# A change to a kernel

A Trainium2 kernel in Tile. Each change is traced through the code before it is run; then its result is given, and at the end why.

## The inputs

From the reference program:

~~~python
D_MODEL = 1024
BATCH = 1
SEQ = 512
DEPTH = 2
GRID_W = 64
CTX_LEN = 256
EPS = 1e-6
N_HEADS = 8
HEAD_DIM = 64
V_DIM = 2 * HEAD_DIM
QK_W = N_HEADS * 2 * HEAD_DIM
ATTN_W = N_HEADS * V_DIM
ROPE_HALF = HEAD_DIM // 2
ROPE_BASE = 10000.0
Q_BLOCK = 128
POOL_SIZES = (2, 4, 8, 16)
N_POOL_GROUPS = 4
POOL_W = D_MODEL
POOL_G = POOL_W // N_POOL_GROUPS
CONV_W = D_MODEL
CONV_K = 3
N_BRANCH = 3
N_MOD = 6
N_KEYS = 128
N_EXPERTS = N_KEYS * N_KEYS
PEER_HEADS = 8
PEER_TOPK = 16
PEER_QDIM = 256
PEER_HALF = PEER_QDIM // 2
PEER_CHUNK = 128
Q_OFF = 0
K_OFF = Q_OFF + QK_W
V_OFF = K_OFF + QK_W
POOL_OFF = V_OFF + ATTN_W
CIN_OFF = POOL_OFF + POOL_W
CB_OFF = CIN_OFF + CONV_W
CC_OFF = CB_OFF + CONV_W
GATE_OFF = CC_OFF + CONV_W
IN_W = GATE_OFF + N_BRANCH * D_MODEL
kernel_name = "hybrid_diffattn_pool_shortconv_peer_dit"
_drawn_inputs = setup_inputs
def setup_inputs(seed: int = 0) -> dict:
    key = jax.random.key(seed)
    ks = jax.random.split(key, 22)
    f32 = jnp.float32
    L = DEPTH
    D = D_MODEL
    def nrm(k, shape, scale):
        return jax.random.normal(k, shape, f32) * scale
    def gain(k, shape):
        return 1.0 + 0.05 * jax.random.normal(k, shape, f32)
    return {
        "x": nrm(ks[0], (BATCH, SEQ, D), 1.0),
        "c": nrm(ks[1], (BATCH, D), 1.0),
        "ctx": nrm(ks[2], (BATCH, CTX_LEN, D), 1.0),
        "c_ctx": nrm(ks[3], (D,), 1.0),
        "norm1_g": gain(ks[4], (L, D)),
        "norm2_g": gain(ks[5], (L, D)),
        "w_mod": nrm(ks[6], (L, D, N_MOD * D), 0.5 * D ** -0.5),
        "b_mod": nrm(ks[7], (L, N_MOD * D), 0.02),
        "w_in": nrm(ks[8], (L, D, IN_W), D ** -0.5),
        "q_norm_g": gain(ks[9], (L, HEAD_DIM)),
        "k_norm_g": gain(ks[10], (L, HEAD_DIM)),
        "lam_vecs": nrm(ks[11], (L, 4, HEAD_DIM), 0.1),
        "attn_norm_g": gain(ks[12], (L, V_DIM)),
        "pool_w": nrm(ks[13], (L, N_POOL_GROUPS, POOL_G, POOL_G), POOL_G ** -0.5),
        "pool_scale": gain(ks[14], (L, POOL_W)),
        "conv_w": nrm(ks[15], (L, CONV_K, CONV_W), CONV_K ** -0.5),
        "conv_out_w": nrm(ks[16], (L, CONV_W, D), CONV_W ** -0.5),
        "w_out": nrm(ks[17], (L, D, D), D ** -0.5),
        "peer_wq": nrm(ks[18], (L, D, PEER_HEADS * PEER_QDIM), D ** -0.5),
        "peer_keys": nrm(ks[19], (L, PEER_HEADS, 2, N_KEYS, PEER_HALF), PEER_HALF ** -0.5),
        "peer_u": nrm(ks[20], (L, N_EXPERTS, D), D ** -0.5),
        "peer_v": nrm(ks[21], (L, N_EXPERTS, D), PEER_HEADS ** -0.5),
    }
def setup_inputs(seed=0):
    import zlib
    import numpy as np
    out = dict(_drawn_inputs(seed))
    spreads = {}
    factors = {'norm2_g': 2.794,
     'q_norm_g': 7.742,
     'k_norm_g': 7.627,
     'lam_vecs': 3.848,
     'attn_norm_g': 5.159,
     'pool_scale': 4.116}
    for name, (base, spread) in spreads.items():
        noise = np.random.default_rng([zlib.crc32(name.encode()), seed]).standard_normal(out[name].shape)
        drawn = base * np.exp(spread * noise) if base else spread * noise
        out[name] = __import__('jax').numpy.asarray(drawn.astype(out[name].dtype))
    for name, factor in factors.items():
        out[name] = (out[name] * factor).astype(out[name].dtype)
    return out
~~~

## The kernel

This version passes the check below. Parts that the changes do not touch are left out, as marked.

~~~python
import math
from contextlib import ExitStack, contextmanager
import numpy as np
import concourse.bass as bass
import concourse.bacc as bacc
import concourse.tile as tile
from concourse import mybir
from concourse.bass_utils import run_bass_kernel_spmd
from concourse.masks import make_identity
import concourse._compat as _compat
def _warn_once_fixed(msg, *args, **kwargs):
    kwargs.pop("level", None)
_compat.warn_once_per_call_stack = _warn_once_fixed
_compat.log.warn_once_per_call_stack = _warn_once_fixed
F32 = mybir.dt.float32
F32R = mybir.dt.float32r
F16 = mybir.dt.float16
BF = mybir.dt.bfloat16
I32 = mybir.dt.int32
U32 = mybir.dt.uint32
AF = mybir.ActivationFunctionType
OP = mybir.AluOpType
AX = mybir.AxisListType
PSUM = bass.MemoryType.PSUM
P = 128
D = 1024
KT = D // P
NX, NC, NT = 512, 256, 768
DEPTH = 2
EPS = 1e-6
NH = 8
HD = 64
POOLS = (2, 4, 8, 16)
XT = NX // P
CT = NC // P
TT = XT + CT
NEG = -3.0e38
C_G1, C_G2, C_BM, C_CW, C_PS, C_AG, C_C = 0, 16, 32, 128, 176, 192, 194
N_COLS = 210
R_QG, R_KG, R_LV = 0, 64, 128
CTX = {"schedule_with_timeline_sim": True}
GS = float(2 ** 15)
class Stream:
    def __init__(self, o, n, i):
        self.o, self.n, self.i = o, n, i
        self.t0, self.nt = o // P, n // P
        self.h = self.l = None
    def sub(self, k, t):
        return self.h[:, k, t * P:(t + 1) * P], self.l[:, k, t * P:(t + 1) * P]
class Net:
    def __init__(self, tc, a, out, dbg=None):
        self.tc, self.nc, self.a, self.out, self.dbg = tc, tc.nc, a, out, dbg or {}
    @contextmanager
    def prio(self, shift):
        tc = self.tc
        p0 = tc.cur_priority
        tc.cur_priority = max(0, p0 + shift)
        base = tc.cur_priority
        yield
        tc.cur_priority = p0 + (tc.cur_priority - base)
    def pool(self, es, name, bufs=1, space=None, side=None):
        kw = {"space": space} if space is not None else {}
        if side is not None:
            kw["side"] = side
        return es.enter_context(self.tc.tile_pool(name=name, bufs=bufs, reuse_waits="tile", **kw))
    def split(self, hi, lo, src):
        self.nc.scalar.activation(hi, src, AF.Copy)
        self.nc.vector.tensor_tensor(lo, src, hi.bitcast(F32), op=OP.subtract)
    def mm3(self, ps, lh, ll, rh, rl, start, stop):
        mm = self.nc.tensor.matmul
        mm(ps, lh, rh, start=start, stop=False)
        mm(ps, lh, rl, start=False, stop=False)
        mm(ps, ll, rh, start=False, stop=stop)
    def rsqrt_small(self, pool, x, shape, tag):
        v = self.nc.vector
        y = pool.tile(shape, F32, tag=tag + "y", name=tag + "y")
        t = pool.tile(shape, F32, tag=tag + "t", name=tag + "t")
        v.tensor_scalar(t.bitcast(I32), x.bitcast(I32), 1, None, op0=OP.arith_shift_right)
        v.tensor_scalar(y.bitcast(I32), t.bitcast(I32), -1.0, float(0x5F3759DF), op0=OP.mult, op1=OP.add)
        for _ in range(3):
            v.tensor_tensor(t, y, y, op=OP.mult)
            v.scalar_tensor_tensor(t, t, -0.5, x, op0=OP.mult, op1=OP.mult)
            v.scalar_tensor_tensor(y, t, 1.5, y, op0=OP.add, op1=OP.mult)
        return y
    def rsqrt_wide(self, pool, src, scale, shape, tag):
        nc = self.nc
        m = pool.tile(shape, F32, tag=tag + "m", name=tag + "m")
        y = pool.tile(shape, F32, tag=tag + "y", name=tag + "y")
        t = pool.tile(shape, F32, tag=tag + "t", name=tag + "t")
        nc.scalar.activation(y, src, AF.Abs_reciprocal_sqrt, scale=scale, bias=self.eps[:shape[0]])
        nc.vector.tensor_scalar(m, src, -0.5 * scale, -0.5 * EPS, op0=OP.mult, op1=OP.add)
        nc.vector.tensor_tensor(t, y, y, op=OP.mult)
        nc.vector.tensor_tensor(t, t, m, op=OP.mult)
        nc.vector.scalar_tensor_tensor(y, t, 1.5, y, op0=OP.add, op1=OP.mult)
        return y
    def load_w(self, src, kts, cols):
        hi, lo = [], []
        step = min(4, kts)
        for k0 in range(0, kts, step):
            raw = self.wpool.tile([P, step, cols], F32, tag="wraw", name="wraw", bufs=3)
            self.nc.sync.dma_start(raw, src[:, k0 * cols:(k0 + step) * cols].rearrange("p (k c) -> p k c", c=cols))
            h = self.wpool.tile([P, step, cols], F32R, tag="whi", name="whi", bufs=self.wbufs)
            lw = self.wpool.tile([P, step, cols], F32R, tag="wlo", name="wlo", bufs=self.wbufs)
# ... lines 104 to 108 left out
    def sub(self, w, cb):
        return [x[:, cb * P:(cb + 1) * P] for x in w[0]], [x[:, cb * P:(cb + 1) * P] for x in w[1]]
    def proj_t(self, pp, w, streams, kts=KT, tag="mm"):
        res = []
        for s in streams:
            ps = pp.tile([P, s.n], F32, tag=tag, name="mm")
            for k in range(kts):
                self.mm3(ps, w[0][k], w[1][k], s.h[:, k], s.l[:, k], k == 0, k == kts - 1)
            res.append((ps, s))
        return res
    def col(self, base, l, per, j):
        c = base + per * l + j
        return self.cols[:, c:c + 1]
    def consts(self, cp):
        nc, a = self.nc, self.a
        self.ident = cp.tile([P, P], F32, name="ident")
        make_identity(nc, self.ident)
        self.identr = cp.tile([P, P], F32R, name="identr")
        nc.scalar.activation(self.identr, self.ident, AF.Copy)
        self.ones = cp.tile([P, P], F32, name="ones")
        nc.vector.memset(self.ones, 1.0)
        self.eps = cp.tile([P, 1], F32, name="eps")
        nc.vector.memset(self.eps, EPS)
        self.cols = cp.tile([P, N_COLS], F32, name="cols")
        nc.sync.dma_start(self.cols, a["cols"])
        self.csil = cp.tile([P, KT, 2], F32, name="csil")
        nc.scalar.activation(self.csil.rearrange("p a b -> p (a b)"), self.cols[:, C_C:C_C + 16], AF.Silu)
        self.edge = cp.tile([P, 4, 16], F32, name="edge")
        nc.sync.dma_start(self.edge.rearrange("p a b -> p (a b)"), a["edge"])
        self.modT = [cp.tile([P, 48, 2], F32, name=f"modT{l}") for l in range(DEPTH)]
        self.neglam = [cp.tile([P, 1], F32, name=f"nlam{l}") for l in range(DEPTH)]
        self.agc = [cp.tile([P, 1], F32, name=f"agc{l}") for l in range(DEPTH)]
        self.a1 = [cp.tile([P, KT, 2], F32, name=f"a1_{l}") for l in range(DEPTH)]
        self.a2 = [cp.tile([P, KT, 2], F32, name=f"a2_{l}") for l in range(DEPTH)]
    def rotary(self, l, pool):
        nc, a = self.nc, self.a
        lam_init = 0.8 - 0.6 * math.exp(-0.3 * l)
        rows = pool.tile([P, 384], F32, name="rows")
        r = a["rows"]
        nc.sync.dma_start(rows, bass.AP(tensor=r.tensor, offset=r.offset + 384 * l, ap=[[0, P], [1, 384]]))
        cs = pool.tile([P, XT, 2, 32], F32, name="cs")
        nc.sync.dma_start(cs.rearrange("p a b c -> p (a b c)"), a["rope"])
        lv = rows[:, R_LV:R_LV + 256].rearrange("p (a b) -> p a b", b=HD)
        pr = pool.tile([P, 2, HD], F32, name="pr")
        nc.vector.tensor_tensor(pr, lv[:, 0::2], lv[:, 1::2], op=OP.mult)
        sm = pool.tile([P, 2], F32, name="lsm")
        nc.vector.tensor_reduce(sm, pr, axis=AX.X, op=OP.add)
        nc.scalar.activation(sm, sm, AF.Exp)
        df = pool.tile([P, 1], F32, name="ldf")
# ... lines 158 to 160 left out
        rc = pool.tile([P, 2, XT, HD], F32, name="rc")
        rs = pool.tile([P, 2, XT, HD], F32, name="rs")
# ... lines 163 to 171 left out
    def modulation(self, l, parts, mp, pp):
        nc, a = self.nc, self.a
        for s in parts:
            row = mp.tile([P, 512], F32, name="mrow", bufs=1)
            nc.gpsimd.memset(row, 0.0)
            ps = pp.tile([P, 512], F32, tag="mm", name="mps")
            for kh in range(4):
                ws = []
                for g in range(4):
                    w = mp.tile([P, 2, 512], F32, name="mw", bufs=self.mbufs)
# ... lines 182 to 190 left out
            pt = pp.tile([P, 4, P], F32, tag="mm", name="mpt")
# ... lines 192 to 203 left out
    def norm(self, l, s, h, ag, mi, name, nat=None, between=None, side=None):
        nc = self.nc
        n = s.n
        with ExitStack() as es:
            np_ = self.pool(es, "nrm" + name, side=side)
            pp = self.pool(es, "nrmp" + name, space=PSUM, side=side)
            ps = pp.tile([P, n], F32, name="nps")
            for k in range(KT):
                sq = np_.tile([P, n], F32, name="nsq", bufs=2)
# ... lines 213 to 217 left out
            if nat is not None:
                rows, q0 = nat
                nrow = np_.tile([P, n // P - q0, D], F32, name="nrow")
            for k in range(KT):
                t = np_.tile([P, n], F32, name="nt", bufs=2)
# ... lines 223 to 226 left out
                if nat is not None:
                    f = np_.tile([P, n - q0 * P], F32, name="nfull", bufs=2)
                    nc.scalar.activation(f, t[:, q0 * P:], AF.Identity, bias=b)
                    tr = pp.tile([P, n - q0 * P], F32, name="ntr", bufs=2)
# ... lines 231 to 235 left out
    def qkv(self, l, streams, kinds):
        nc, a = self.nc, self.a
        with ExitStack() as es:
# ... lines 239 to 242 left out
            for hp in range(NH // 2):
                for kind in kinds:
                    w = self.load_w(a["w_in"][l, {"q": 0, "k": 4, "v": 8}[kind] + hp], KT, 256)
                    for s in streams:
                        if l == DEPTH - 1 and s.i and kind == "q":
                            continue
                        for u in range(s.nt // 2):
                            ps = pm.tile([P, 2, 256], F32, tag="mm", name="qk")
# ... lines 251 to 254 left out
                            if kind == "v":
                                vh = ap_.tile([P, 2, 2, P], F32R, tag="vh", name="vh")
                                vl = ap_.tile([P, 2, 2, P], F32R, tag="vl", name="vl")
# ... lines 258 to 266 left out
    def qk_tile(self, l, ap_, pt_, i, hp, s, u, ps, rot):
# ... lines 268 to 270 left out
        sq = ap_.tile([P, 8, HD], F32, tag="qt", name="sq")
        nc.scalar.activation(sq, psg, AF.Square)
        ss = ap_.tile([P, 8], F32, tag="ss", name="ss")
# ... lines 274 to 276 left out
        y = ap_.tile([P, 8, HD], F32, tag="qy", name="qy")
        nc.vector.tensor_tensor(y, psg, r[:, :, None].to_broadcast([P, 8, HD]), op=OP.mult)
        z = ap_.tile([P, 8, HD], F32, tag="qz", name="qz")
        y4 = y.rearrange("p (t g) c -> p t g c", t=2)
        z4 = z.rearrange("p (t g) c -> p t g c", t=2)
        if s.i == 0:
            t1 = ap_.tile([P, 8, HD], F32, tag="qt", name="qt")
# ... lines 284 to 294 left out
        st = ap_.tile([P, 2, 2, 2 * P], F32R, tag="st", name="st")
        if i == 0:
            zz = ap_.tile([P, 4, 4, HD], F32R, tag="zz", name="zz")
# ... lines 298 to 302 left out
        else:
            zz = ap_.tile([P, 8, 2, HD], F32R, tag="zz", name="kk")
            kl = ap_.tile([P, 8, HD], F32R, tag="kl_", name="kl_")
# ... lines 306 to 308 left out
        for t in range(2):
            tr = pt_.tile([P, 4, P], F32R, tag="tr", name="tr")
# ... lines 311 to 316 left out
        if i == 1:
            sl = ap_.tile([P, 2, 2 * P], F32R, tag="sl", name="sl")
            tr = pt_.tile([P, 4, P], F32R, tag="tr", name="tr")
# ... lines 320 to 325 left out
    def attend(self, l, es, parts, side=None):
# ... lines 327 to 331 left out
        for s, k0, nk in parts:
            qs, ks = slice(s.o, s.o + s.n), slice(k0 * P, (k0 + nk) * P)
            for h in range(NH):
                q = ap_.tile([P, 2, s.n], F32R, tag="hq", name="hq")
                nc.gpsimd.dma_start(q, self.qd[l][h][:, :, qs])
                k = ap_.tile([P, 2, nk * P], F32R, tag="hk", name="hk")
                nc.gpsimd.dma_start(k, self.kd[l][h][:, :, ks])
                kl = ap_.tile([P, nk * P], F32R, tag="hkl", name="hkl")
                nc.gpsimd.dma_start(kl, self.ld[l][h][:, ks])
                v = [ap_.tile([P, nk, P], F32R, tag=f"hv{x}", name=f"hv{x}") for x in range(2)]
# ... lines 342 to 344 left out
    def head(self, l, ap_, pss, pt_, q, k, kl, v, h, s, nk):
        nc, nq = self.nc, s.nt
        A = []
        for qt in range(nq):
            qc = qt * P
            at = ap_.tile([P, nk * P], F32, tag="a", name="at", bufs=6)
            A.append(at)
            for i in range(2):
                sc = pss.tile([P, nk * P], F32, tag="sc", name="sc")
# ... lines 354 to 359 left out
                mx = ap_.tile([P, 1], F32, tag="mx", name="mx", bufs=4)
                nc.vector.tensor_reduce(mx, sc, axis=AX.X, op=OP.max)
                nc.vector.tensor_scalar(mx, mx, -(HD ** -0.5), None, op0=OP.mult)
                p_ = ap_.tile([P, nk * P], F32, tag="p", name="p", bufs=2)
                sm = ap_.tile([P, 1], F32, tag="smx", name="smx", bufs=4)
                nc.scalar.activation(p_, sc, AF.Exp, bias=mx, scale=HD ** -0.5, accum_out=sm)
                rc = ap_.tile([P, 1], F32, tag="rcx", name="rcx", bufs=4)
# ... lines 367 to 372 left out
        po = pt_.tile([P, nq * P], F32, tag="po", name="po")
        for kt in range(nk):
            tr = pt_.tile([P, nq * P], F32, tag="tr", name="tr2")
            for qt in range(nq):
                nc.tensor.transpose(tr[:, qt * P:(qt + 1) * P], A[qt][:, kt * P:(kt + 1) * P], self.ident)
            th = ap_.tile([P, nq * P], F32R, tag="th", name="th", bufs=2)
            tl = ap_.tile([P, nq * P], F32R, tag="tl", name="tl", bufs=2)
            self.split(th, tl, tr)
            self.mm3(po, v[0][:, kt], v[1][:, kt], th, tl, kt == 0, kt == nk - 1)
        ot = ap_.tile([P, nq * P], F32, tag="ot", name="ot", bufs=2)
        nc.scalar.activation(ot, po, AF.Copy)
        nc.scalar.dma_start(self.od[l][h * P:(h + 1) * P, s.o:s.o + s.n], ot)
    def attn_gate(self, l, s, pp):
        nc, a = self.nc, self.a
        with ExitStack() as es:
            gp = self.pool(es, f"rg{l}{s.i}", 2)
            sel = gp.tile([P, NH, NH], F32, name="sel", bufs=1)
# ... lines 390 to 392 left out
            selb = gp.tile([NH, NH, P], F32, name="selb", bufs=1)
            nc.vector.tensor_copy(selb, self.ident[:NH, :NH][:, :, None].to_broadcast([NH, NH, P]))
            o = gp.tile([P, NH, s.n], F32, name="ol", bufs=1)
            ss = pp.tile([P, s.n], F32, tag="mm", name="hss")[:NH]
            for j in range(NH):
                nc.sync.dma_start(o[:, j], self.od[l][j * P:(j + 1) * P, s.o:s.o + s.n])
                t = gp.tile([P, s.n], F32, tag="osq", name="osq")
                nc.scalar.activation(t, o[:, j], AF.Square)
                nc.tensor.matmul(ss, sel[:, j], t, start=j == 0, stop=j == NH - 1)
            R = self.rsqrt_wide(gp, ss, 1.0 / P, [NH, s.n], "hr")
            for c in range(4):
                w = self.load_w(a["w_in"][l, 28 + c], KT, 256)
                for cb in range(2):
                    j = 2 * c + cb
                    ps = self.proj_t(pp, self.sub(w, cb), [s])[0][0]
                    g = gp.tile([P, s.n], F32, tag="rg", name="rg")
                    nc.scalar.activation(g, ps, AF.Sigmoid)
                    q = gp.tile([P, s.n], F32, tag="rq", name="rq")
                    nc.sync.dma_start(q, self.pd[l][j * P:(j + 1) * P, s.o:s.o + s.n])
                    rb = pp.tile([P, s.n], F32, tag="mm", name="hrb")
# ... lines 413 to 417 left out
    def pooling(self, l, streams, pp):
        nc, a = self.nc, self.a
        with ExitStack() as es:
            bp = self.pool(es, f"pl{l}{streams[0].i}", 2)
            for gi, win in enumerate(POOLS):
                lo_, hi_ = win // 2, win - 1 - win // 2
                w = self.load_w(a["w_in"][l, 12 + gi], KT, 256)
                Q = []
                for s in streams:
                    q = Stream(s.o, s.n, s.i)
                    q.h = bp.tile([P, 2, s.n], F32R, tag=f"ph{s.i}", name="ph", bufs=1)
                    q.l = bp.tile([P, 2, s.n], F32R, tag=f"pl{s.i}", name="pl", bufs=1)
                    Q.append(q)
                for cb in range(2):
                    for (ps, s), q in zip(self.proj_t(pp, self.sub(w, cb), streams), Q):
                        m = s.n
                        u = bp.tile([P, m + 16], F32, tag="pu", name="pu")
# ... lines 435 to 438 left out
                        while step < win:
                            ln -= step
                            c2 = bp.tile([P, m + 16], F32, tag="ps", name="psum2", bufs=3)
# ... lines 442 to 448 left out
                        d = bp.tile([P, m], F32, tag="pd", name="pd")
# ... lines 450 to 453 left out
                for cb in range(2):
                    for ps, s in self.proj_t(pp, self.sub(wg, cb), streams):
                        g = bp.tile([P, s.n], F32, tag=f"pg{s.i}", name="pg", bufs=2)
# ... lines 457 to 465 left out
    def conv(self, l, s, pp, z):
        nc, a = self.nc, self.a
        m = s.n
        with ExitStack() as es:
            cp = self.pool(es, f"cv{l}{s.i}", 2)
            for c in range(4):
                zs, ys = [], []
                w = self.load_w(a["w_in"][l, 16 + c], KT, 256)
                for cb in range(2):
                    ps = self.proj_t(pp, self.sub(w, cb), [s])[0][0]
                    zt = cp.tile([P, m + 2], F32, tag="z", name="z", bufs=2)
# ... lines 477 to 481 left out
                for cb in range(2):
# ... lines 483 to 485 left out
                    y = cp.tile([P, m], F32, tag="y", name="y", bufs=2)
# ... lines 487 to 496 left out
    def conv_gate(self, l, s, pp, gp, c, bufs):
        w = self.load_w(self.a["w_in"][l, 36 + c], KT, 256)
        g = []
        for cb in range(2):
            t = gp.tile([P, s.n], F32, tag="cg", name="cg", bufs=bufs)
            self.nc.scalar.activation(t, self.proj_t(pp, self.sub(w, cb), [s])[0][0], AF.Sigmoid)
            g.append(t)
        return g
    def conv_out(self, l, s, pp, z, m, gates):
        nc, a = self.nc, self.a
        with ExitStack() as es:
            zp = self.pool(es, f"co{l}{s.i}", 1)
            for c in range(4):
                g = gates[2 * c:2 * c + 2] if gates else self.conv_gate(l, s, pp, zp, c, 3)
                w = self.load_w(a["conv_out_w"][l, c], KT, 256)
                for cb in range(2):
                    j, t = 2 * c + cb, g[cb]
                    q = zp.tile([P, s.n], F32, tag="cq", name="cq", bufs=3)
# ... lines 515 to 518 left out
    def out_proj(self, l, s, pp, m, h):
        nc, a = self.nc, self.a
        with ExitStack() as es:
            op_ = self.pool(es, f"op{l}{s.i}", 2)
            for c in range(4):
                w = self.load_w(a["w_out"][l, c], KT, 256)
                for cb in range(2):
                    j = 2 * c + cb
                    t = op_.tile([P, s.n], F32, name="oht")
# ... lines 528 to 532 left out
    def top16(self, mp, s, vals, idx, n):
        v = self.nc.vector
        v.max(out=vals[:, 0:8], in_=s)
        v.max_index(out=idx[:, 0:8], in_max=vals[:, 0:8], in_values=s)
        r = mp.tile([P, n], F32, tag=f"mr{n}", name="mr", bufs=2)
        v.match_replace(out=r, in_to_replace=vals[:, 0:8], in_values=s, imm_value=NEG)
        v.max(out=vals[:, 8:16], in_=r)
        v.max_index(out=idx[:, 8:16], in_max=vals[:, 8:16], in_values=r)
    def keys(self, l, y, mp, pp, sp, tv, ti):
        nc, a = self.nc, self.a
        keys = mp.tile([P, 16, P], F32, name="keys", bufs=1)
        nc.sync.dma_start(keys.rearrange("p a b -> p (a b)"), a["keysT"][l])
        for c in range(8):
            w = self.load_w(a["wq"][l, c], KT, 256)
            for cb in range(2):
                hi = 2 * c + cb
                for ps, s in self.proj_t(pp, self.sub(w, cb), [y]):
                    q = mp.tile([P, s.n], F32, tag="rq", name="rq")
                    nc.scalar.activation(q, ps, AF.Copy)
                    for t in range(s.nt):
                        sc = sp.tile([P, P], F32, tag="rsc", name="rsc")
                        nc.tensor.matmul(sc, q[:, t * P:(t + 1) * P], keys[:, hi], start=True, stop=True)
                        self.top16(mp, sc, tv[t][:, hi], ti[t][:, hi], P)
    def pick(self, mp, tv, ti):
# ... lines 557 to 559 left out
        tf = mp.tile([P, 2, 16, 8], F16, name="tf")
        for i in range(2):
            v.tensor_copy(tf[:, i], ti[:, i::2].rearrange("p h k -> p k h"))
        cand = mp.tile([P, 8, 10, 8], F32, name="cand")
# ... lines 564 to 568 left out
        top = mp.tile([P, 8, 16], F32, name="top")
        pos = mp.tile([P, 8, 16], U32, name="pos")
        for h in range(8):
            self.top16(mp, cand[:, h].rearrange("p a b -> p (a b)"), top[:, h], pos[:, h], 80)
        e = mp.tile([P, 8, 16], F32, name="ge")
        v.tensor_tensor(e, top, top[:, :, 0:1].to_broadcast([P, 8, 16]), op=OP.subtract)
        nc.scalar.activation(e, e, AF.Exp)
        z = mp.tile([P, 8], F32, name="gz")
        v.tensor_reduce(z, e, axis=AX.X, op=OP.add)
        v.reciprocal(z, z)
        g = mp.tile([P, 16, 8], F32, name="gg")
        v.tensor_tensor(g, e.rearrange("p h k -> p k h"), z[:, None].to_broadcast([P, 16, 8]), op=OP.mult)
        ri = mp.tile([P, 128], I32, name="ri")
        ci = mp.tile([P, 128], I32, name="ci")
# ... lines 583 to 585 left out
        rf = mp.tile([P, 128], F32, name="rf")
        cf = mp.tile([P, 128], F32, name="cf")
        v.tensor_copy(rf, ri)
        v.tensor_copy(cf, ci)
        last = mp.tile([P, 128], F32, name="last")
        v.scalar_tensor_tensor(last, rf, 9.0, cf, op0=OP.is_equal, op1=OP.mult)
        j1 = mp.tile([P, 128], F32, name="j1")
        v.tensor_scalar(j1, rf, -1.0, 0.0, op0=OP.add, op1=OP.max)
        j1h = mp.tile([P, 128], F16, name="j1h")
        v.tensor_tensor(j1h, j1, last, op=OP.add)
        j2 = mp.tile([P, 128], F32, name="j2")
        v.tensor_tensor(j2, cf, last, op=OP.subtract)
        v.tensor_scalar(rf, rf, 1.0, 8.0, op0=OP.is_equal, op1=OP.mult)
        j2h = mp.tile([P, 128], F16, name="j2h")
        v.tensor_tensor(j2h, j2, rf, op=OP.add)
        picked = []
        for i, j in ((0, j1h), (1, j2h)):
            eq = mp.tile([P, 16, 128], F16, tag="eq", name="eq", bufs=1)
# ... lines 604 to 608 left out
            o = mp.tile([P, 128], F32, name=f"pk{i}")
# ... lines 610 to 612 left out
    def slots_t(self, mp, sp, sl, c, i1, i2, g):
        nc = self.nc
        tr = sp.tile([P, 3, P], F32, tag="rsc", name="rtr")
        for x, src in enumerate((i1, i2, g)):
            nc.tensor.transpose(tr[:, x], src, self.ident)
        for x in range(2):
            nc.scalar.activation(sl[x][:, c:c + P], tr[:, x], AF.Copy)
        gs = mp.tile([P, P], F32, name="gs")
        nc.scalar.activation(gs, tr[:, 2], AF.Copy, scale=GS)
        nc.scalar.activation(sl[2][:, c:c + P], gs, AF.Copy)
        nc.vector.tensor_tensor(sl[3][:, c:c + P], gs, sl[2][:, c:c + P], op=OP.subtract)
    def gates(self, l, mp, pp, sl, b, iota8, gd):
        nc = self.nc
        v = nc.vector
        st = mp.tile([P, P, 32], F32, name="gst", bufs=2)
        for q in range(4):
            t0 = b * 32 + q * 8
            A = mp.tile([P, P, 8], F16, name="gA", bufs=2)
            E = mp.tile([P, P, 8], F16, name="gE", bufs=2)
            B = [mp.tile([P, P, 8], F16, name=f"gB{x}", bufs=2) for x in range(2)]
            ex = lambda x: sl[x][:, None, t0:t0 + 8].to_broadcast([P, P, 8])
            v.tensor_tensor(A, iota8, ex(0), op=OP.is_equal)
            v.tensor_tensor(E, iota8, ex(1), op=OP.is_equal)
            for x in range(2):
                v.tensor_tensor(B[x], E, ex(2 + x), op=OP.mult)
            for u in range(2):
                ps = pp.tile([P, 4, P], F32, tag="gps", name="gps")
                for t in range(4):
                    for x in range(2):
                        nc.tensor.matmul(ps[:, t], A[:, :, 4 * u + t], B[x][:, :, 4 * u + t], start=x == 0, stop=x == 1)
                o = q * 8 + u * 4
                nc.scalar.activation(st[:, :, o:o + 4], ps.rearrange("p t i -> p i t"), AF.Copy, scale=1.0 / GS)
        nc.scalar.dma_start(gd[b], st.rearrange("p i t -> p (i t)"))
    def hidden(self, l, y, up, uq, ahead):
        nc, a = self.nc, self.a
        for c in range(32):
            ge = up.tile([P, 4, y.n], F32, name="ge", bufs=2)
            for e in range(4):
                with self.prio(-ahead):
                    raw = up.tile([P, KT, P], F32, name="uraw", bufs=3)
                    nc.sync.dma_start(raw.rearrange("p k e -> p (k e)"), a["uT"][l, 4 * c + e])
                    uh = up.tile([P, KT, P], F32R, name="uh", bufs=2)
                    ul = up.tile([P, KT, P], F32R, name="ul", bufs=2)
                    self.split(uh, ul, raw)
                hid = uq.tile([P, y.n], F32, name="hid", bufs=2)
                for k in range(KT):
                    self.mm3(hid, uh[:, k], ul[:, k], y.h[:, k], y.l[:, k], k == 0, k == KT - 1)
                with self.prio(-ahead):
                    nc.scalar.activation(ge[:, e], hid, AF.Gelu_apprx_tanh)
            with self.prio(-ahead):
                nc.scalar.dma_start(self.hidd[c][:, :4 * y.n], ge.rearrange("p e t -> p (e t)"))
    def weigh(self, n, va, C):
        nc, nb = self.nc, n // 32
        Wh, Wl = [], []
        for c in range(self.EC * C, self.EC * C + self.EC):
            G = va.tile([P, nb, 4, 32], F32, name="G", bufs=2)
            src = self.gd[0:nb].rearrange("b p (c x) -> p b c x", c=32)[:, :, c]
            nc.sync.dma_start(G.rearrange("p b i t -> p b (i t)"), src)
            ge = va.tile([P, 4, n], F32, name="gel", bufs=2)
            nc.sync.dma_start(ge.rearrange("p e t -> p (e t)"), self.hidd[c][:, :4 * n])
            for e in range(4):
                gv = ge[:, e].rearrange("p (b t) -> p b t", t=32)
                nc.vector.tensor_tensor(gv, gv, G[:, :, e], op=OP.mult)
                wh = va.tile([P, n], F32R, name="wh", bufs=4 * self.EC + 2)
                wl = va.tile([P, n], F32R, name="wl", bufs=4 * self.EC + 2)
                self.split(wh, wl, ge[:, e])
                Wh.append(wh)
                Wl.append(wl)
        return Wh, Wl
    def values(self, l, n, va, vf, vb, vq, acc, last):
        nc, a, EC = self.nc, self.a, self.EC
        for C in range(32 // EC):
            Wh, Wl = self.weigh(n, va, C)
            for dq in range(4):
                V = []
                for c in range(EC * C, EC * C + EC):
                    first = C == 0 and dq == 0
                    p_, nr, ns = (vf, 1, EC) if first else (vb, 3, EC + 2)
                    raw = p_.tile([P, 4, 256], F32, name="vraw", bufs=nr)
                    nc.sync.dma_start(raw.rearrange("p e d -> p (e d)"), a["v"][l, c, dq])
                    vh = p_.tile([P, 4, 256], F32R, name="vh", bufs=ns)
                    vl = p_.tile([P, 4, 256], F32R, name="vl", bufs=ns)
                    self.split(vh, vl, raw)
                    V += [(vh[:, e], vl[:, e]) for e in range(4)]
                for db in range(2):
                    j = 2 * dq + db
                    ps = vq.tile([P, n], F32, name="dps", bufs=3)
                    for e in range(4 * EC):
                        self.mm3(ps, V[e][0][:, db * P:(db + 1) * P], V[e][1][:, db * P:(db + 1) * P], Wh[e], Wl[e],
                                 e == 0, e == 4 * EC - 1)
                    if C == 0:
                        nc.vector.tensor_copy(acc[:, j, :n], ps)
                    else:
                        nc.vector.tensor_tensor(acc[:, j, :n], ps, acc[:, j, :n], op=OP.add)
                    if C == 32 // EC - 1:
                        last(j)
    def gathered(self, l, tiles, gp, gq, nat, late):
        nc, a = self.nc, self.a
        def fetch(t, idx, s):
            r = gp.tile([P, D], F32, tag="row", name="row", bufs=3)
            nc.gpsimd.indirect_dma_start(out=r, out_offset=None, in_=a[t],
                                         in_offset=bass.IndirectOffsetOnAxis(ap=idx[:, s:s + 1], axis=0))
            return r
        for row, idx, g, hsrc, i, dst in tiles:
            with self.prio(late):
                x = gp.tile([P, D], F32, name="gx", bufs=1)
                nc.sync.dma_start(x, nat[row:row + P, :])
                acc = gp.tile([P, D], F32, name="gacc", bufs=2)
                for h in range(8):
                    hid = gp.tile([P, 16], F32, name="ghid", bufs=2)
                    for k in range(16):
                        r = fetch("peer_u", idx, h * 16 + k)
                        junk = gp.tile([P, D], BF, name="gjunk", bufs=1)
                        nc.vector.scalar_tensor_tensor(out=junk, in0=r, scalar=1.0, in1=x, op0=OP.mult, op1=OP.mult,
                                                       accum_out=hid[:, k:k + 1])
                    w = gp.tile([P, 16], F32, name="gw", bufs=2)
                    nc.scalar.activation(w, hid, AF.Gelu_apprx_tanh)
                    nc.vector.tensor_tensor(w, w, g[:, h * 16:h * 16 + 16], op=OP.mult)
                    for k in range(16):
                        r = fetch("peer_v", idx, h * 16 + k)
                        if h == 0 and k == 0:
                            nc.vector.tensor_scalar(acc, r, w[:, k:k + 1], None, op0=OP.mult)
                        else:
                            nc.vector.scalar_tensor_tensor(acc, r, w[:, k:k + 1], acc, op0=OP.mult, op1=OP.add)
            for k in range(KT):
                tr = gq.tile([P, P], F32, tag="gtr", name="gtr", bufs=1)
                nc.tensor.transpose(tr, acc[:, k * P:(k + 1) * P], self.ident)
                t = gp.tile([P, P], F32, name="ghs", bufs=2)
                nc.sync.dma_start(t, hsrc[k * P:(k + 1) * P])
                nc.vector.scalar_tensor_tensor(t, tr, self.modT[l][:, 40 + k, i:i + 1], t, op0=OP.mult, op1=OP.add)
                nc.sync.dma_start(dst[k * P:(k + 1) * P], t)
    def load_norm(self, l, s, hsrc, between=None):
        with ExitStack() as es:
            hp = self.pool(es, f"h{l}{s.i}")
            h = hp.tile([P, KT, s.n], F32, name="h")
            for k in range(KT):
                self.nc.sync.dma_start(h[:, k], hsrc[k * P:(k + 1) * P, s.o:s.o + s.n])
            self.norm(l, s, h, self.a1, 0, f"a{l}{s.i}", between=between)
    def run(self):
        nc, tc, a = self.nc, self.tc, self.a
        dt = lambda name, shape=(D, NT): tc.dram_tile(list(shape), F32, name=name)
        L = range(DEPTH)
# ... lines 755 to 760 left out
        self.natd = [dt("natd0", (NC, D)), dt("natd1", (P, D))]
        self.gd = dt("gd", (NX // 32, P, P * 32))
        self.hidd = dt("hidd", (32, P, 4 * NX))
        self.EC = 2
# ... lines 765 to 773 left out
    def parts(self, es, name, s, side=None):
        p = self.pool(es, name, side=side)
        s.h = p.tile([P, KT, s.n], F32R, tag="hi", name="hi")
        s.l = p.tile([P, KT, s.n], F32R, tag="lo", name="lo")
        return p
# ... lines 779 to 818 left out
    def mixers(self, l, s, pp, xp, order, attn=None):
        z, m, gates = Stream(s.o, s.n, s.i), Stream(s.o, s.n, s.i), []
        with ExitStack() as es:
            for c in order:
# ... lines 823 to 831 left out
                elif c == "k":
                    gp = self.pool(es, f"cg{l}{s.i}")
                    for i in range(4):
                        gates += self.conv_gate(l, s, pp, gp, i, KT)
                else:
                    self.parts(es, f"m{l}{s.i}", m)
                    self.conv_out(l, s, pp, z, m, gates)
            self.dump(f"merged{l}", m)
            h = xp.tile([P, KT, s.n], F32, tag="hi", name="hmid")
            self.out_proj(l, s, pp, m, h)
        return h
    def gather_pools(self, l):
        ges = ExitStack()
        return ges, (self.pool(ges, f"gs{l}", 1, side="right"), self.pool(ges, f"ga{l}", 1, side="right"),
                     self.pool(ges, f"gaq{l}", 1, PSUM, side="right"))
    def gather(self, l, pools, mp, tv, ti, rows, cols, i, late):
        nc = self.nc
        small, gp, gq = pools
        i1, i2, g = self.pick(mp, tv, ti)
        ix = small.tile([P, P], I32, name=f"ix{rows}")
        gk = small.tile([P, P], F32, name=f"gk{rows}")
        if l:
            nc.vector.tensor_scalar(i2, i2, float(l * P * P), None, op0=OP.add)
        nc.vector.scalar_tensor_tensor(ix, i1, float(P), i2, op0=OP.mult, op1=OP.add)
        nc.vector.tensor_copy(gk, g)
        dst = self.hout if l == 0 else self.out
        self.gathered(l, [(rows, ix, gk, self.hmid[l][:, cols], i, dst[:, cols])], gp, gq, self.natd[l], late)
    def ranks(self, mp):
        self.rank = mp.tile([P, 16, P], F16, name="rank")
        self.nc.gpsimd.iota(self.rank, pattern=[[1, 16], [0, P]], base=0, channel_multiplier=0, allow_small_or_imprecise_dtypes=True)
    def ctx_ffn(self, l, h):
        R = "right"
        ges, pools = self.gather_pools(l)
        w0 = self.wpool, self.wbufs
        with ExitStack() as es:
            tp = self.pool(es, f"tvc{l}", side=R)
            tv = [tp.tile([P, 16, 16], F32, name=f"tv{t}") for t in range(CT)]
            ti = [tp.tile([P, 16, 16], U32, name=f"ti{t}") for t in range(CT)]
            with ExitStack() as e1:
                self.wpool, self.wbufs = self.pool(e1, f"wpc{l}", side=R), 2
                Y = Stream(NX, NC, 1)
# ... lines 873 to 878 left out
            with ExitStack() as e1:
                mp = self.pool(e1, f"pkc{l}", 1, side=R)
                self.ranks(mp)
                for t in range(CT):
                    c = NX + t * P
                    self.gather(l, pools, mp, tv[t], ti[t], t * P, slice(c, c + P), 1, 40000)
        self.wpool, self.wbufs = w0
        return ges
    def ffn(self, l, ges, e3, h):
        nc = self.nc
        Y = Stream(0, NX, 0)
        e2, eu = ExitStack(), ExitStack()
        nd = XT if l == 0 else XT - 1
        n = nd * P
        if nd < XT:
            ges, pools = self.gather_pools(l)
        yp = self.pool(e2, f"yn{l}", side="right")
        up, uq = self.pool(eu, f"up{l}", side="right"), self.pool(eu, f"uq{l}", 1, PSUM, side="right")
        Y.h = yp.tile([P, KT, NX], F32R, name="yh")
        Y.l = yp.tile([P, KT, NX], F32R, name="yl")
        self.norm(l, Y, h, self.a2, 3, f"b{l}0", nat=(self.natd[l], nd) if nd < XT else None)
        e3.close()
        with ExitStack() as e5:
            tp, sp = self.pool(e5, f"tv{l}"), self.pool(e5, f"rs{l}", 2, PSUM)
            tv = [tp.tile([P, 16, 16], F32, name=f"tv{t}") for t in range(XT)]
            ti = [tp.tile([P, 16, 16], U32, name=f"ti{t}") for t in range(XT)]
            sl = [tp.tile([P, NX], F16, name=f"sl{x}") for x in range(4)]
# ... lines 906 to 909 left out
            with ExitStack() as e6:
                mp, pp = self.pool(e6, f"pk{l}", 1), self.pool(e6, f"pkp{l}", 2, PSUM)
                iota8 = mp.tile([P, P, 8], F16, name="iota8")
# ... lines 913 to 916 left out
                for t in range(nd):
                    i1, i2, g = self.pick(mp, tv[t], ti[t])
                    self.slots_t(mp, sp, sl, t * P, i1, i2, g)
                    for b in range(4):
                        self.gates(l, mp, pp, sl, 4 * t + b, iota8, self.gd)
        Yd = Stream(0, n, 0)
        Yd.h, Yd.l = Y.h[:, :, :n], Y.l[:, :, :n]
        self.hidden(l, Yd, up, uq, 12000)
        with ExitStack() as es:
            va, vq = self.pool(es, f"va{l}"), self.pool(es, f"vq{l}", 1, PSUM)
            vf = self.pool(es, f"vf{l}")
            eu.close()
            e2.close()
            eh = ExitStack()
            acc = self.pool(eh, f"acc{l}", side="right").tile([P, KT, n], F32, name="acc")
            vb = self.pool(es, f"vb{l}")
            if l == 0:
                self.mbufs = 4
# ... lines 935 to 937 left out
            def last(j):
                ht = vb.tile([P, n], F32, name="fh", bufs=2)
                nc.sync.dma_start(ht, self.hmid[l][j * P:(j + 1) * P, 0:n])
                nc.vector.scalar_tensor_tensor(acc[:, j], acc[:, j], self.modT[l][:, 40 + j, 0:1], ht, op0=OP.mult, op1=OP.add)
                dst = self.out if l == DEPTH - 1 else self.hout
                nc.sync.dma_start(dst[j * P:(j + 1) * P, 0:n], acc[:, j])
            self.values(l, n, va, vf, vb, vq, acc, last)
        return ges, eh, acc
    def dump(self, name, *ts):
        if name in self.dbg:
            d = self.dbg[name]
            for t in ts:
                if isinstance(t, Stream):
                    t = (t.h.bitcast(F32), t.o)
                elif not isinstance(t, tuple):
                    t = (t, 0)
                n = t[0].shape[2]
                if t[1] < d.shape[1]:
                    self.nc.sync.dma_start(d[:, t[1]:t[1] + n].rearrange("(k p) t -> p k t", p=P), t[0])
def layouts(inp):
    f = lambda x: np.ascontiguousarray(np.asarray(x))
    I = {k: np.asarray(v) for k, v in inp.items()}
# ... lines 960 to 985 left out
def tables():
    nf = 16
    inv = np.float32(10000.0) ** (-np.arange(nf, dtype=np.float32) / np.float32(nf))
    t = np.arange(NX)
    ang = np.concatenate([(t // 64).astype(np.float32)[:, None] * inv, (t % 64).astype(np.float32)[:, None] * inv], axis=1)
    cs = np.stack([np.cos(ang), np.sin(ang)], axis=1).astype(np.float32)
    edge = np.ones((4, 16), np.float32)
    for i, w in enumerate(POOLS):
        lo, hi = w // 2, w - 1 - w // 2
        for t in range(lo):
            edge[i, t] = w / (t + hi + 1)
        for t in range(hi):
            edge[i, 8 + t] = w / (lo + hi - t)
    return {"rope": np.ascontiguousarray(cs.reshape(XT, P, 64).transpose(1, 0, 2).reshape(P, XT * 64)),
            "edge": np.ascontiguousarray(np.broadcast_to(edge.reshape(1, 64), (P, 64)))}
def kernel(**inputs):
    nc = bacc.Bacc("TRN2", target_bir_lowering=False, num_devices=1)
    arrays = layouts(inputs)
    a = {k: nc.dram_tensor(k, v.shape, F32, kind="ExternalInput").ap() for k, v in arrays.items()}
    out = nc.dram_tensor("out", (D, NX), F32, kind="ExternalOutput").ap()
    with tile.TileContext(nc, **CTX) as tc:
        Net(tc, a, out).run()
    r = run_bass_kernel_spmd(nc, [arrays], core_ids=[0])
    return np.ascontiguousarray(r.results[0]["out"].T)[None]
~~~

## The check

Each version is built for the chip and then run in the instruction-level simulator with its race detector on. The run must end, and the outputs must be finite and agree with the reference within bounds. A version can fail by a data race, a semaphore race, a deadlock, NaN or inf, wrong values, a read of memory that it has not written, or a refusal by the build. The simulator fills memory that was never written with NaN and refuses most reads of bytes that still belong to an earlier tile. Tile gives a tile its slot at its first write; tiles of one tag take their slots in the order in which the code first writes them, while other ready work may be reordered; a deadlock over slots is found when the kernel is built. The race detector takes semaphore waits and drains, with what follows from them, as order. Queue order serves between TensorE's matmuls and transposes, except in the row-tile case below; on another engine it does not order a compute instruction's write after an earlier compute instruction's read, whatever the distance. It also counts as data races, when nothing orders them, two engines on one PSUM bank and 32-partition quadrant, reads included; two matmuls from different row tiles of one tiling mode into one bank and quadrant; and two Pool instructions in which different Q7 cores both read or both write the same 16 partitions, the cores being counted from each operand's start partition. A wait on an engine's compute instruction covers its earlier compute instructions. Most reads of SBUF or PSUM bytes last written under another tensor's name are refused, padding included.

## Change 1, to the kernel above

~~~diff
--- before.py
+++ after.py
@@ -633,8 +633,9 @@
             ex = lambda x: sl[x][:, None, t0:t0 + 8].to_broadcast([P, P, 8])
             v.tensor_tensor(A, iota8, ex(0), op=OP.is_equal)
             v.tensor_tensor(E, iota8, ex(1), op=OP.is_equal)
-            for x in range(2):
-                v.tensor_tensor(B[x], E, ex(2 + x), op=OP.mult)
+            v.tensor_tensor(B[0], E, ex(2), op=OP.mult)
+            for t in range(8):
+                nc.scalar.activation(B[1][:, :, t], E[:, :, t], AF.Copy, scale=sl[3][:, t0 + t:t0 + t + 1])
             for u in range(2):
                 ps = pp.tile([P, 4, P], F32, tag="gps", name="gps")
                 for t in range(4):
@@ -643,10 +644,11 @@
                 o = q * 8 + u * 4
                 nc.scalar.activation(st[:, :, o:o + 4], ps.rearrange("p t i -> p i t"), AF.Copy, scale=1.0 / GS)
         nc.scalar.dma_start(gd[b], st.rearrange("p i t -> p (i t)"))
-    def hidden(self, l, y, up, uq, ahead):
+    def hidden(self, l, y, up, uq, kept, ahead):
         nc, a = self.nc, self.a
         for c in range(32):
-            ge = up.tile([P, 4, y.n], F32, name="ge", bufs=2)
+            k = c - 32 + len(kept)
+            ge = kept[k] if k >= 0 else up.tile([P, 4, y.n], F32, name="ge", bufs=2)
             for e in range(4):
                 with self.prio(-ahead):
                     raw = up.tile([P, KT, P], F32, name="uraw", bufs=3)
@@ -660,16 +662,21 @@
                 with self.prio(-ahead):
                     nc.scalar.activation(ge[:, e], hid, AF.Gelu_apprx_tanh)
             with self.prio(-ahead):
-                nc.scalar.dma_start(self.hidd[c][:, :4 * y.n], ge.rearrange("p e t -> p (e t)"))
-    def weigh(self, n, va, C):
+                if k < 0:
+                    nc.scalar.dma_start(self.hidd[c][:, :4 * y.n], ge.rearrange("p e t -> p (e t)"))
+    def weigh(self, n, va, cs, kept):
         nc, nb = self.nc, n // 32
         Wh, Wl = [], []
-        for c in range(self.EC * C, self.EC * C + self.EC):
+        for c in cs:
             G = va.tile([P, nb, 4, 32], F32, name="G", bufs=2)
             src = self.gd[0:nb].rearrange("b p (c x) -> p b c x", c=32)[:, :, c]
             nc.sync.dma_start(G.rearrange("p b i t -> p b (i t)"), src)
-            ge = va.tile([P, 4, n], F32, name="gel", bufs=2)
-            nc.sync.dma_start(ge.rearrange("p e t -> p (e t)"), self.hidd[c][:, :4 * n])
+            k = c - 32 + len(kept)
+            if k >= 0:
+                ge = kept[k]
+            else:
+                ge = va.tile([P, 4, n], F32, name="gel", bufs=2)
+                nc.sync.dma_start(ge.rearrange("p e t -> p (e t)"), self.hidd[c][:, :4 * n])
             for e in range(4):
                 gv = ge[:, e].rearrange("p (b t) -> p b t", t=32)
                 nc.vector.tensor_tensor(gv, gv, G[:, :, e], op=OP.mult)
@@ -679,13 +686,14 @@
                 Wh.append(wh)
                 Wl.append(wl)
         return Wh, Wl
-    def values(self, l, n, va, vf, vb, vq, acc, last):
+    def values(self, l, n, va, vf, vb, vq, acc, kept, last):
         nc, a, EC = self.nc, self.a, self.EC
-        for C in range(32 // EC):
-            Wh, Wl = self.weigh(n, va, C)
+        chunks = [range(c, c + EC) for c in range(32 - EC, -1, -EC)]
+        for C, cs in enumerate(chunks):
+            Wh, Wl = self.weigh(n, va, cs, kept)
             for dq in range(4):
                 V = []
-                for c in range(EC * C, EC * C + EC):
+                for c in cs:
                     first = C == 0 and dq == 0
                     p_, nr, ns = (vf, 1, EC) if first else (vb, 3, EC + 2)
                     raw = p_.tile([P, 4, 256], F32, name="vraw", bufs=nr)
@@ -902,7 +910,7 @@
             tp, sp = self.pool(e5, f"tv{l}"), self.pool(e5, f"rs{l}", 2, PSUM)
             tv = [tp.tile([P, 16, 16], F32, name=f"tv{t}") for t in range(XT)]
             ti = [tp.tile([P, 16, 16], U32, name=f"ti{t}") for t in range(XT)]
-            sl = [tp.tile([P, NX], F16, name=f"sl{x}") for x in range(4)]
+            sl = [tp.tile([P, NX], F32 if x == 3 else F16, name=f"sl{x}") for x in range(4)]
             with ExitStack() as e6:
                 self.wpool, self.wbufs = self.pool(e6, f"wpk{l}"), 4
                 mp, pp = self.pool(e6, f"ky{l}", 2), self.pool(e6, f"kyp{l}", 2, PSUM)
@@ -921,8 +929,10 @@
                         self.gates(l, mp, pp, sl, 4 * t + b, iota8, self.gd)
         Yd = Stream(0, n, 0)
         Yd.h, Yd.l = Y.h[:, :, :n], Y.l[:, :, :n]
-        self.hidden(l, Yd, up, uq, 12000)
         with ExitStack() as es:
+            kp = self.pool(es, f"kept{l}")
+            kept = [kp.tile([P, 4, n], F32, name=f"kept{k}") for k in range(3 if l else 0)]
+            self.hidden(l, Yd, up, uq, kept, 12000)
             va, vq = self.pool(es, f"va{l}"), self.pool(es, f"vq{l}", 1, PSUM)
             vf = self.pool(es, f"vf{l}")
             eu.close()
@@ -941,7 +951,7 @@
                 nc.vector.scalar_tensor_tensor(acc[:, j], acc[:, j], self.modT[l][:, 40 + j, 0:1], ht, op0=OP.mult, op1=OP.add)
                 dst = self.out if l == DEPTH - 1 else self.hout
                 nc.sync.dma_start(dst[j * P:(j + 1) * P, 0:n], acc[:, j])
-            self.values(l, n, va, vf, vb, vq, acc, last)
+            self.values(l, n, va, vf, vb, vq, acc, kept, last)
         return ges, eh, acc
     def dump(self, name, *ts):
         if name in self.dbg:
~~~

### Trace

1. The diff, hunk by hunk.
- `gates`: `B[1]` is now filled by eight ScalarE `activation(..., AF.Copy, scale=sl[3][:, t0 + t:t0 + t + 1])`, reading `E` and `sl[3]`. `B[0]` stays on VectorE.
- `hidden`: new parameter `kept`, new name `k = c - 32 + len(kept)`. `ge` is `kept[k]` or a "ge" slot.
- `hidden`, store: `nc.scalar.dma_start(self.hidd[c]...)` is now under `if k < 0`.
- `weigh`: takes `cs` and `kept`. `ge` is `kept[k]`, or "gel" loaded from `self.hidd[c]`.
- `values`: chunks run in descending order, and the inner loop is over `cs`.
- `ffn`: `sl[3]` becomes F32 (2048 B instead of 1024 B).
- `ffn`: new left pool `kept{l}`, with 0 tiles for l=0 and 3 tiles of [P, 4, n] F32 for l=1. `hidden` moves inside `es`.
- `ffn`: `values` gets `kept`.

2. `gates`, operands. `E[:, :, t]` is [P, 128] F16 with a step of 8 elements, in SBUF. `B[1][:, :, t]` has the same shape. The scale is a [P, 1] fp32 slice of SBUF, which ScalarE takes as a per-partition pointer scale. For q=0, b=0: t0=0, columns 0..7. For q=3, b=15: t0=15*32+24=504, columns 504..511, within NX=512. t=0..7 fills all of `B[1]` before `matmul(ps[:, t], A..., B[x]...)` reads it. Tile puts the waits between VectorE's write of `E`, ScalarE, and TensorE. The numbers: E is 0 or 1 and the product is rounded to F16, so the value is the fp16 residual as before, now rounded once here instead of in `slots_t`. No fault.

3. `sl[3]` in `slots_t`: `nc.vector.tensor_tensor(sl[3][:, c:c + P], gs, sl[2][:, c:c + P], op=OP.subtract)` writes it in F32, under that name, before `gates` reads those columns. For t=0 it writes 0..127 and `gates` b=0..3 reads 0..127. The only reader printed with `ex` was `ex(2 + x)` for x=1, now gone. The growth is 1 KiB on the left side.

4. Space for `kept` at l=1, n=384. Each tile is 4*384*4=6144 B, three are 18432 B. With `va` (G 12288, gel 12288, wh 15360, wl 15360 = 55296), `vf` 20480, `up` (12288+12288+16384=40960), `yn` 32768 and the gather pools (27904+1024=28928) the sum is 196864 B. The same moment at l=0, without kept, is 73728+20480+45056+32768+29952=201984 B, and that one is already built by the passing kernel. The l=1 sum is below it, if what is open outside (in `run`, left out) is no larger.

5. Pool order. `kept` is entered first in `es` and is on the left, so it closes after `va`, `vf` and `vb`. `eu` and `e2` are on the right. No crossing is seen. The kept slots fall on space used by the e5 pools, whose readers (`gates`) do not need `hidden`, so no slot cycle follows.

6. `values` order. EC=2, so `range(30, -1, -2)` gives 30, 28, ..., 0: sixteen chunks. C=0 copies into `acc`, C=15 calls `last(j)`, and `C == 32 // EC - 1` is 15. Weights `Wh[e]` and `V[e]` both follow `cs`. Does `kept` index correctly at l=1? C=0: c=30 gives k=1, c=31 gives k=2. C=1: c=28 gives k=-1, read from `hidd[28]`; c=29 gives k=0. C=15: c=0 and 1 give -31 and -30, from `hidd`. Each kept tile is multiplied by G once. This side agrees with its intent.

7. `hidden`, which chunks reach `hidd`? For l=0, `kept` is empty: c=0 gives k=-32, so `ge` comes from `up.tile`. Then the body of `for e in range(4)` runs `for k in range(KT): self.mm3(hid, uh[:, k], ...)`. This is the same function scope, so the name `k` is rebound to 0, 1, ..., 7. After e=3 it holds 7.

8. Then comes `if k < 0: nc.scalar.dma_start(self.hidd[c][:, :4 * y.n], ...)` with k=7: false. Does some trip escape? c=0: k=7 at the test. c=15: recomputed to -17, selects `up.tile`, then 7 at the test. c=31: -1, then 7. KT=8 always, so the inner loop always runs. At l=1 likewise: c=0 has -29, then 7. The store is never emitted in either layer. The selection of `ge` itself is made before the rebinding and stays correct.

9. Is there another writer of `self.hidd`? It is created by `dt("hidd", (32, P, 4 * NX))` as a DRAM tile. The printed code writes it only in `hidden`. The parts left out of `ffn` and `run` cannot be quoted, but the passing kernel's store was the one in `hidden`.

10. The reader: at l=0, C=0, c=30, `k = 30 - 32 + 0 = -2`, so `nc.sync.dma_start(ge.rearrange(...), self.hidd[c][:, :4 * n])` reads 128 x 2048 fp32 words of `hidd[30]` that nothing wrote. Every one of the 32 chunks at l=0 does so. With no writer there is no dependency to wait on either. If the read were let through, the NaN fill would pass into `gel`, the product, `wh`, the PSUM sum and `acc`. The primary event is the read itself; NaN is its consequence.

11. Remaining places. The "ge" slots at l=0 are still written by Gelu and now have no reader, which frees them early and harms nothing. `ge[:, e]` in kept tiles at l=1 is fully written for e=0..3 before `weigh`. No race is added.

12. Weighing. The `gates` change, the kept pool and the chunk order hold. The rebound `k` is certain on every schedule and takes away the only visible store to `hidd`, which layer 0 then reads. The forecast is a read of never-written memory, with NaN as the next likeliest label should the DMA be let through.

Verdict before the run: it reads memory that it has not written, or goes out of bounds (chance of passing: 2 in 100).

### Result

The version produced NaN or inf.

~~~text
NonfiniteError: hidd_77 has 262144 nan elements, 100%
~~~

## Trying a fix

Steps 7 to 10 found this fault: the inner `for k in range(KT)` leaves `k` at 7, so the store under `if k < 0` is never emitted. The message's `hidd_77`, 262144 elements and 100% nan, is one whole 128 x 2048 chunk of `hidd`. A repair needs a separate name for the kept index.

~~~diff
--- before.py
+++ after.py
@@ -648,6 +648,6 @@
         nc, a = self.nc, self.a
         for c in range(32):
-            k = c - 32 + len(kept)
-            ge = kept[k] if k >= 0 else up.tile([P, 4, y.n], F32, name="ge", bufs=2)
+            kc = c - 32 + len(kept)
+            ge = kept[kc] if kc >= 0 else up.tile([P, 4, y.n], F32, name="ge", bufs=2)
             for e in range(4):
                 with self.prio(-ahead):
@@ -663,5 +663,5 @@
                     nc.scalar.activation(ge[:, e], hid, AF.Gelu_apprx_tanh)
             with self.prio(-ahead):
-                if k < 0:
+                if kc < 0:
                     nc.scalar.dma_start(self.hidd[c][:, :4 * y.n], ge.rearrange("p e t -> p (e t)"))
     def weigh(self, n, va, cs, kept):
~~~

With `kc` untouched by the matmul loop, layer 0 stores all 32 chunks and layer 1 stores chunks 0 to 28, while 29 to 31 stay in `kept`; `weigh` reads exactly these. The patch adds no tile. The build already accepted the space, but the restored stores bring back waits on the two "ge" slots, and the early `kept` pool and the descending chunks have not yet been checked by values. These remain the smaller risk. Chance of passing: 88 in 100.

The patched version passed the check.

The run confirms that with `kc` the stores reach `hidd` and that the values agree, though the patched version was not run on a chip. The patch cures the fault and gives up no part of the change: layer 1 still keeps three chunks on chip. The `gates` change, the `kept` pool and the descending chunks passed together, so none is proven alone. In `weigh` the tested `k` is rebound by no loop, so it needs no mending.

## Why change 1 failed

The deciding rule is Python's scoping: a `for` target is an ordinary name of the function, and keeps its last value after the loop. Before the change the store stood under no test, and nothing read `k` after the matmul loop. A chip would be harmed too: the code never stores the Gelu results in `hidd`, so `weigh` would multiply whatever that DRAM held (not run).

The trace in hindsight. The cause was right, but the reported event was not the one ranked first. Steps 7 and 8 decided it.

Step 12 is false in "a read of never-written memory, with NaN as the next likeliest label": the check reported NaN elements. Step 6 is false in "C=15: c=0 and 1 give -31 and -30": with the three kept tiles of layer 1, `c - 32 + len(kept)` gives -29 and -28. Both are still negative, so its reading from `hidd` stands. The sums 196864 B and 201984 B hold when recounted.

The patched version keeps the `gates` change, the `kept` pool and the descending chunks, and its pass bears out the conclusions of steps 2 to 6 for the simulator. Step 4 had rested partly on lines of `run` that are left out, and step 9 on unseen parts of `ffn` and `run`.

To carry over. When a change adds a local name that is read after an existing loop, check whether that loop rebinds the name; if it does, evaluate the later use with the value left by the last trip. If that use is a test that guards the only store to a DRAM tile, follow it to the first load of that tile.
